# A change to a kernel

A Trainium2 kernel in Tile. Each change is traced through the code before it is run; then its result is given, and at the end why.

## The inputs

From the reference program:

~~~python
D_MODEL = 1024
BATCH = 1
SEQ = 1024
DEPTH = 2
N_MIXERS = 2
N_A_LAYERS = (DEPTH + 1) // 2
N_B_LAYERS = DEPTH // 2
HGRN_EXPAND = 128
HGRN_HEADS = D_MODEL // HGRN_EXPAND
HGRN_HEAD_K = HGRN_EXPAND
HGRN_HEAD_V = D_MODEL // HGRN_HEADS
HGRN_CHUNK = 32
CONV_WIDTH = 31
D_FF = 4 * D_MODEL
DEEPNORM_ALPHA = (2.0 * DEPTH) ** 0.25
DEEPNORM_BETA = (8.0 * DEPTH) ** -0.25
LN_EPS = 1e-5
RMS_EPS = 1e-6
GATE_EPS = 1e-6
kernel_name = "hgrn2_conformer_interleaved_deepnorm"
_drawn_inputs = setup_inputs
def setup_inputs(seed: int = 0) -> dict:
    key = jax.random.key(seed)
    ks = jax.random.split(key, 20)
    D, F, K = D_MODEL, D_FF, CONV_WIDTH
    beta = DEEPNORM_BETA
    def nrm(k, shape, scale):
        return jax.random.normal(k, shape, jnp.float32) * scale
    x = nrm(ks[0], (BATCH, SEQ, D), 1.0)
    ln_mix_g = 1.0 + nrm(ks[1], (DEPTH, D), 0.02)
    ln_mix_b = nrm(ks[2], (DEPTH, D), 0.02)
    ln_ffn_g = 1.0 + nrm(ks[3], (DEPTH, D), 0.02)
    ln_ffn_b = nrm(ks[4], (DEPTH, D), 0.02)
    ffn_w1 = nrm(ks[5], (DEPTH, D, F), D ** -0.5 * beta)
    ffn_w2 = nrm(ks[6], (DEPTH, F, D), F ** -0.5 * beta)
    col_scale = jnp.concatenate([jnp.ones((2 * D,), jnp.float32), jnp.full((D,), beta, jnp.float32),
                                 jnp.ones((D,), jnp.float32)])
    a_w_in = nrm(ks[7], (N_A_LAYERS, D, 4 * D), D ** -0.5) * col_scale
    a_lb_logits = nrm(ks[8], (N_A_LAYERS, D), 0.5)
    a_norm_g = 1.0 + nrm(ks[9], (N_A_LAYERS, D), 0.02)
    a_w_out = nrm(ks[10], (N_A_LAYERS, D, D), D ** -0.5 * beta)
    b_w_pw1 = nrm(ks[11], (N_B_LAYERS, D, 2 * D), D ** -0.5)
    b_b_pw1 = nrm(ks[12], (N_B_LAYERS, 2 * D), 0.02)
    b_w_dw = nrm(ks[13], (N_B_LAYERS, K, D), K ** -0.5)
    b_b_dw = nrm(ks[14], (N_B_LAYERS, D), 0.02)
    b_ln_g = 1.0 + nrm(ks[15], (N_B_LAYERS, D), 0.02)
    b_ln_b = nrm(ks[16], (N_B_LAYERS, D), 0.02)
    b_w_pw2 = nrm(ks[17], (N_B_LAYERS, D, D), D ** -0.5 * beta)
    b_b_pw2 = nrm(ks[18], (N_B_LAYERS, D), 0.02)
    return {"x": x, "ln_mix_g": ln_mix_g, "ln_mix_b": ln_mix_b, "ln_ffn_g": ln_ffn_g, "ln_ffn_b": ln_ffn_b,
            "ffn_w1": ffn_w1, "ffn_w2": ffn_w2,
            "a_w_in": a_w_in, "a_lb_logits": a_lb_logits, "a_norm_g": a_norm_g, "a_w_out": a_w_out,
            "b_w_pw1": b_w_pw1, "b_b_pw1": b_b_pw1, "b_w_dw": b_w_dw, "b_b_dw": b_b_dw,
            "b_ln_g": b_ln_g, "b_ln_b": b_ln_b, "b_w_pw2": b_w_pw2, "b_b_pw2": b_b_pw2}
def setup_inputs(seed=0):
    import zlib
    import numpy as np
    out = dict(_drawn_inputs(seed))
    spreads = {}
    factors = {'a_norm_g': 8.0,
     'b_b_pw1': 8.0,
     'b_b_dw': 7.133,
     'b_ln_g': 8.0,
     'b_ln_b': 8.0,
     'b_b_pw2': 4.16}
    for name, (base, spread) in spreads.items():
        noise = np.random.default_rng([zlib.crc32(name.encode()), seed]).standard_normal(out[name].shape)
        drawn = base * np.exp(spread * noise) if base else spread * noise
        out[name] = __import__('jax').numpy.asarray(drawn.astype(out[name].dtype))
    for name, factor in factors.items():
        out[name] = (out[name] * factor).astype(out[name].dtype)
    return out
~~~

## The kernel

This version passes the check below. Parts that the changes do not touch are left out, as marked.

~~~python
from contextlib import ExitStack
from math import prod
import concourse.bass as bass
import concourse.tile as tile
from concourse import mybir
from concourse.masks import make_identity
F32 = mybir.dt.float32
F32R = mybir.dt.float32r
I32 = mybir.dt.int32
AF = mybir.ActivationFunctionType
ALU = mybir.AluOpType
PSUM = bass.MemoryType.PSUM
P = 128
D = 1024
S = 1024
KB = D // P
H = 8
HT = 512
NTB = HT // P
TAPS = 31
PAD = TAPS - 1
NFC = 8
ALPHA = 4.0 ** 0.25
LN_EPS = 1e-5
RMS_EPS = 1e-6
GATE_EPS = 1e-6
QSCALE = 2.0**-30
NRM, LB, BPW1, BDW, CLG, CLB, TAP = 0, 8, 16, 32, 40, 48, 56
NPAR = TAP + KB * TAPS
KBYTES = 220
NPOOL = 12
SEQ = "P00 P01 P02 P03 P04 P05 P06 P07 P10 P11 P12 P13 N0 P14 F0 P15 P16 S0 P17 UA0 UA1 UA2 UA3 UA4 N1 UA5 F1 UA6 S1 UA7 UB0 UB1 UB2 UB3 UB4 UB5 UB6 UB7"
ORDER = (1, 2, 6, 5, 7, 3, 4)
class Ring:
    def __init__(self, views):
        self.views, self.at = list(views), 0
    def __call__(self):
        self.at += 1
        return self.views[(self.at - 1) % len(self.views)]
class Slots:
    def __init__(self, nc, vector, slots, raws=None, spare=None, rate=0, until=0):
        self.nc, self.vector, self.slots, self.raws = nc, vector, slots, raws
        self.queue, self.todo, self.behind = [], [], []
        self.spare, self.rate, self.until, self.made = spare, rate, until, 0
    def plan(self, aps):
        self.todo.extend(aps)
    def split(self, slot, raw, c=slice(None)):
        self.nc.scalar.copy(out=slot[:, 0, c], in_=raw[:, c])
        self.vector.tensor_tensor(out=slot[:, 1, c], in0=raw[:, c], in1=slot[:, 0, c].bitcast(F32), op=ALU.subtract)
    def load(self, pieces=1):
        src, slot = self.todo.pop(0), self.slots()
        self.queue.append(slot)
        if isinstance(src, tuple):
# ... lines 54 to 58 left out
        if self.behind:
            self.nc.gpsimd.tensor_copy(out=raw[:, :1], in_=self.behind.pop())
        step = 1024 // pieces
        for i in range(pieces):
# ... lines 63 to 70 left out
    def ahead(self, n):
        while self.todo and len(self.queue) < n:
            for _ in self.load():
                pass
    def take(self, n=1):
        self.ahead(n)
        got, self.queue = self.queue[:n], self.queue[n:]
        return got
class Clocked:
    def __init__(self, engine, clock, cost):
        self.engine, self.clock, self.cost = engine, clock, cost
    def __getattr__(self, name):
        op = getattr(self.engine, name)
        def timed(*args, **kw):
            self.clock[0] += self.cost(name, args, kw)
            return op(*args, **kw)
        return timed
WAIT = object()
class Background:
    def __init__(self):
        self.jobs, self.pooled, self.chores = [], [], []
        self.pe, self.dve, self.pool, self.margin, self.hold = [0.0], [0.0], [0.0], 0.0, False
    def pump(self):
        now = self.pe[0] - self.margin
        while True:
            busy = False
            for jobs, clock in ((self.pooled, self.pool), (self.jobs, self.dve)):
                if jobs and clock[0] < now and not (self.hold and clock is self.pool):
                    busy |= self.step(jobs)
            if not busy:
                break
        for clock in (self.pool, self.dve):
            clock[0] = max(clock[0], now)
    @staticmethod
    def step(jobs):
        at = next(jobs[0], jobs)
        if at is jobs:
            jobs.pop(0)
        return at is not WAIT
    def flush(self, job):
        for jobs in (self.pooled, self.jobs):
            while job in jobs:
                self.step(jobs)
    def chore(self):
        if self.chores:
            self.chores.pop(0)()
    def done(self):
        while self.chores:
            self.chore()
def columns(ap):
    return prod(ap.shape[1:])
def vector_cost(name, args, kw):
    return 0.13 + columns(kw["out"] if "out" in kw else args[0]) / 900 if name != "bn_stats" else 0.65
def pool_cost(name, args, kw):
    return 0.1 + columns(kw["out"] if "out" in kw else args[0]) / 410
def tensor_cost(name, args, kw):
    return 0.013 + columns(args[0]) / 2390 if name == "matmul" else 0.112
def body(ctx, tc, d, out):
    nc = tc.nc
    cst = ctx.enter_context(tc.tile_pool(name="cst", bufs=1))
    stat = ctx.enter_context(tc.tile_pool(name="stat", bufs=4))
    dram = ctx.enter_context(tc.tile_pool(name="dram", bufs=1, space=bass.MemoryType.DRAM))
    space = ctx.enter_context(tc.tile_pool(name="space", bufs=1)).ring(KBYTES * 1024)
    banks = ctx.enter_context(tc.tile_pool(name="ps", bufs=1, space=PSUM)).tile([P, 8, HT], F32, name="ps")
    edge = [0]
    def view(kb, shape, dt=F32, name="t"):
        at, top = int(kb * 1024), KBYTES * 1024
        if at < edge[0]:
            if edge[0] < top:
                space.tile([P, (top - edge[0]) // 4], F32, name="gap")
            edge[0] = 0
        if at > edge[0]:
            space.tile([P, (at - edge[0]) // 4], F32, name="gap")
        edge[0] = at + (prod(shape) + 7) // 8 * 32
        return space.tile([P, *shape], dt, name=name)
    def ring(kbs, shape, name, dt=F32):
        return Ring([view(kb, shape, dt, name) for kb in kbs])
    def run(kb, n, size):
        return [kb + i * size for i in range(n)]
    def slots(kbs, name):
        return ring(kbs, (2, 1024), name, F32R)
    def raws(kbs, name="raw"):
        return ring(kbs, (1024,), name)
    def bank(ids):
        return Ring([banks[:, i] for i in ids])
    class Room:
        def __init__(self, parts, want):
            self.rings = {}
            parts = [list(p) for p in parts]
            for name, (shape, n, *dt) in sorted(want.items(), key=lambda w: -prod(w[1][0])):
                kb, at = (prod(shape) + 7) // 8 / 32, []
                for _ in range(n):
                    part = next(p for p in parts if p[1] - p[0] >= kb)
                    at.append(part[0])
                    part[0] += kb
                self.rings[name] = ring(at, shape, name, *dt)
        def __call__(self, name):
            return self.rings[name]()
# ... lines 169 to 173 left out
    def acc():
        return rings["mm"]()
    def aux():
        return rings["aux"]().rearrange("p (a b) -> p a b", a=NTB)
    def product(ps, parts, start=True):
        n = len(parts)
        for i, ((lh, ll), (rh, rl)) in enumerate(parts):
            tensor.matmul(ps, lh, rh, start=start and i == 0, stop=False, skip_group_check=not start)
            tensor.matmul(ps, lh, rl, start=False, stop=False, skip_group_check=not start)
            tensor.matmul(ps, ll, rh, start=False, stop=i == n - 1, skip_group_check=not start)
        bg.chore()
        bg.pump()
    def products(pss, lists):
        n = len(lists[0])
        for i in range(n):
            for ps, parts in zip(pss, lists):
                (lh, ll), (rh, rl) = parts[i]
                tensor.matmul(ps, lh, rh, start=i == 0, stop=False)
                tensor.matmul(ps, lh, rl, start=False, stop=False)
                tensor.matmul(ps, ll, rh, start=False, stop=i == n - 1)
    def two(t, *rest):
        return t[(slice(None), 0) + rest], t[(slice(None), 1) + rest]
    def narrow(w, xt):
        return [(two(w, slice(k * P, (k + 1) * P)), two(xt, k)) for k in range(KB)]
    def wide(xt, t, ws):
        return [(two(xt, k, slice(t * P, (t + 1) * P)), two(ws[k // 2], slice((k % 2) * HT, (k % 2 + 1) * HT))) for k in range(KB)]
    def half_x(kb, name):
        return view(kb, (2, KB, HT), F32R, name)
    par = cst.tile([P, NPAR], F32, name="par")
    ident = cst.tile([P, P], F32, name="ident")
# ... lines 204 to 206 left out
    def load_x(h):
        xt = x0T[h]
        for k in range(0, KB, 2):
            raw = xraw().rearrange("p (a b) -> p a b", a=2)
            nc.sync.dma_start(out=raw, in_=d["xT"][h, :, k : k + 2, :])
            for i in range(2):
                nc.scalar.copy(out=xt[:, 0, k + i, :], in_=raw[:, i])
                vector.tensor_tensor(out=xt[:, 1, k + i, :], in0=raw[:, i], in1=xt[:, 0, k + i, :].bitcast(F32), op=ALU.subtract)
            yield xt
# ... lines 216 to 225 left out
    for _ in load_x(1):
# ... lines 227 to 229 left out
    p1 = Room(
        ((128, 160), (192, 200), (212, KBYTES)),
        {
            "mask": ((3, P), 1), "qn": (wide_t, 2), "kn": (wide_t, 2), "at": (rows, 2), "sq": (wide_t, 1), "q": (wide_t, 2), "k": (wide_t, 2),
            "F": (wide_t, 2), "G": (wide_t, 2), "qd": (wide_t, 2), "kd": (wide_t, 2), "dec": ((NTB,), 2), "kt": (rows, 2), "o": (rows, 1), "state": ((P,), 2),
        },
# ... lines 236 to 240 left out
    nhalf = cst.tile([P, 8], F32, name="nhalf")
    nc.gpsimd.memset(nhalf, -0.5)
    one = cst.tile([P, 1], F32, name="one")
    nc.gpsimd.memset(one, 1.0)
    def power_m_half(dst, src, n):
        nc.gpsimd.tensor_tensor(out=dst, in0=src, in1=nhalf[:, :n], op=ALU.pow)
    lg = par[:, LB : LB + H]
    sm = cst.tile([P, 4, H], F32, name="sm")
    lb, oml = cst.tile([P, H], F32, name="lb"), cst.tile([P, H], F32, name="oml")
# ... lines 250 to 256 left out
    def block_sums(name, layer, c, after):
        t = sums[name, layer, c] = dram.tile([4, P, 1024], F32, name=f"sum_{name}{layer}{c}")
        v, w = t.rearrange("a p n -> p a n"), d[name][layer, c].rearrange("a p n -> p a n")
        nc.sync.dma_start(out=t[0:4:2, 0, 0:1], in_=after)
        nc.sync.dma_start(out=v[:, 0:2], in_=w[:, 0:4:2])
        nc.sync.dma_start(out=v[:, 2:4], in_=w[:, 0:2])
        nc.gpsimd.dma_start(out=v[:, 0:2], in_=w[:, 2:4], accum_op=ALU.add)
        for i in (2, 3):
            nc.gpsimd.dma_start(out=v[:, i], in_=v[:, i - 1], accum_op=ALU.add, max_dma_last_dim=4096)
    to_sum = [(*of, c) for of in (("w1q", 0), ("w2", 0), ("w2", 1)) for c in range(NFC)]
    def form(name, layer, c, i):
        w, t = d[name][layer, c], sums[name, layer, c]
        return {1: w[0], 2: w[1], 6: t[2], 5: t[1], 7: t[0], 3: t[3], 4: w[3]}[i]
    od = [[dram.tile([P, NTB, HT], F32, name=f"od{n}{h}") for h in range(2)] for n in range(2)]
    yn = [[None, None], [None, None]]
    def heads_back(n):
        for half in range(2):
            yn[n][half] = view(64 + 16 * n + 8 * half, (NTB, HT), F32, "yn")
            nc.sync.dma_start(out=yn[n][half], in_=od[n][half])
    def gates(n, half, t, ws):
        if True:
# ... lines 278 to 285 left out
            ss = stat.tile([P, 2, 4], F32, tag="ss", name="ss")
# ... lines 287 to 295 left out
    def ps1(name):
        return banks[:, 7, :P] if name == "pst" else banks[:, rps[name]].rearrange("p (a b) -> p a b", a=NTB)
    mask = p1("mask")
    nc.sync.dma_start(out=mask, in_=d["mask"])
    qn, kn, at = ([p1(n) for _ in range(2)] for n in ("qn", "kn", "at"))
    for t in qn + kn + at:
        nc.gpsimd.memset(t, 0.0)
    count = {"nk": 0, "at": 0}
    vts, carry = {}, {}
    def lr(t, n):
        v = t.rearrange("p (b h n) -> p b h n", h=2, n=n)
        return v[:, :, 0, :], v[:, :, 1, :]
    def last(v, n):
        return v[:, :, n - 1 : n].to_broadcast([P, v.shape[1], n])
    def mul(o, a, b):
        vector.tensor_tensor(out=o, in0=a, in1=b, op=ALU.mult)
    def recurrence(h, half, zq, zf, carry):
        sq = p1("sq")
        nc.scalar.activation(sq, zq, AF.Sigmoid)
        q = p1("q")
        vector.scalar_tensor_tensor(out=q, in0=zq, scalar=QSCALE, in1=sq, op0=ALU.mult, op1=ALU.mult)
        k = p1("k")
        nc.scalar.activation(k, zf, AF.Sigmoid)
        nc.scalar.activation(k, k, AF.Identity, bias=lb[:, h : h + 1], scale=oml[:, h : h + 1])
        yield
        vt, state = vts[h // 4][0], carry[h]
        F = p1("F")
        vector.tensor_scalar(out=F, in0=k, scalar1=GATE_EPS, scalar2=None, op0=ALU.max)
        nc.scalar.activation(k, k, AF.Identity, bias=one, scale=-1.0)
        G = p1("G")
        (f_l, f_r), (g_l, g_r) = lr(F, 1), lr(G, 1)
        nc.scalar.copy(out=g_l, in_=f_r)
        nc.gpsimd.memset(g_r, 1.0)
        mul(f_r, f_r, f_l)
        def double(n):
            (f_l, f_r), (g_l, g_r) = lr(F, n), lr(G, n)
            mul(g_l, g_l, last(f_r, n))
            mul(f_r, f_r, last(f_l, n))
        double(2)
        (f_l, f_r), (g_l, g_r) = lr(F, 4), lr(G, 4)
        qd = p1("qd")
        kd = p1("kd")
        (q_l, q_r), (k_l, k_r) = lr(q, 4), lr(k, 4)
        vector.reciprocal(lr(qd, 4)[0], g_l)
        mul(lr(qd, 4)[0], q_l, lr(qd, 4)[0])
        mul(lr(qd, 4)[1], q_r, f_r)
        mul(lr(kd, 4)[0], k_l, g_l)
        vector.reciprocal(lr(kd, 4)[1], f_r)
        mul(lr(kd, 4)[1], k_r, lr(kd, 4)[1])
        A = at[count["at"] % 2]
        count["at"] += 1
        pd = ps1("pd")
        for c in range(NTB):
            tensor.matmul(pd[:, c, :], kd[:, c * P : (c + 1) * P], qd[:, c * P : (c + 1) * P], start=True, stop=True)
        def put(i, ps):
            vector.copy_predicated(A, mask[:, i : i + 1, :].to_broadcast([P, NTB, P]).bitcast(I32), ps)
        put(0, pd)
        double(4)
        pc = None
        for n in (8, 16, 32, 64):
            i = count["nk"] % 2
            count["nk"] += 1
            mul(lr(qn[i], n)[1], lr(q, n)[1], lr(F, n)[1])
            mul(lr(kn[i], n)[0], lr(k, n)[0], lr(G, n)[0])
            if n == 8:
                pe = ps1("pe")
            elif n == 16:
                pc = ps1("pc")
            for c in range(NTB):
                if n <= 16:
                    tensor.matmul(
                        (pe if n == 8 else pc)[:, c, :], kn[i][:, c * P : (c + 1) * P], qn[i][:, c * P : (c + 1) * P], start=True, stop=True
                    )
                else:
                    for s in range(0, P, 2 * n):
                        tensor.matmul(
                            pc[s : s + n, c, s + n : s + 2 * n],
                            kn[i][:, c * P + s : c * P + s + n],
                            qn[i][:, c * P + s + n : c * P + s + 2 * n],
                            start=True,
                            stop=True,
                        )
            if n == 8:
                put(1, pe)
            double(n)
        put(2, pc)
        mul(q, q, F)
        mul(k, k, G)
        dec = p1("dec")
        nc.scalar.copy(out=dec, in_=F.rearrange("p (c n) -> p c n", n=P)[:, :, P - 1])
        pk = ps1("pd")
        for c in range(NTB):
            tensor.transpose(pk[:, c, :], k[:, c * P : (c + 1) * P], ident)
        kt = p1("kt")
        nc.scalar.copy(out=kt, in_=pk)
        po = ps1("po")
        for c in range(NTB):
            vc = vt[:, half * NTB + c, (h % 4) * P : (h % 4 + 1) * P]
            if state is None:
                tensor.matmul(po[:, c, :], A[:, c, :], vc, start=True, stop=True)
            else:
                tensor.matmul(po[:, c, :], A[:, c, :], vc, start=True, stop=False)
                tensor.matmul(po[:, c, :], q[:, c * P : (c + 1) * P], state, start=False, stop=True)
            if half == 1 and c == NTB - 1:
                break
            pst = ps1("pst")
            tensor.matmul(pst, kt[:, c, :], vc, start=True, stop=True)
            new = p1("state")
            if state is None:
                vector.tensor_copy(out=new, in_=pst)
            else:
                vector.scalar_tensor_tensor(out=new, in0=state, scalar=dec[:, c : c + 1], in1=pst, op0=ALU.mult, op1=ALU.add)
            state = new
        o = p1("o")
        nc.scalar.activation(o, po, AF.Copy, scale=1.0 / QSCALE)
        nc.sync.dma_start(out=od[h // 4][half][:, :, h % 4 * P : (h % 4 + 1) * P], in_=o)
        for _ in range(2 if (2 * h + half) % 3 else 1):
            if to_sum:
                block_sums(*to_sum.pop(0), o[:2, 0, :1])
        carry[h] = state
        yield
    def values(n, tb):
        if tb == 0:
            vts[n] = vs(), wv.take(4)
        vt, ws = vts[n]
        ps = acc()
        half, t = divmod(tb, NTB)
        product(ps, wide(x0T[half], t, ws))
        nc.scalar.copy(out=vt[:, tb, :], in_=ps)
    more = iter(range(2 * NTB))
    for h in range(H):
        if h == 4:
            heads_back(0)
            wg = wv.take(4)
        wq, wf = wa.take(2)
        wa.ahead(2)
        carry[h] = None
        for half in range(2):
            zs = [acc(), acc()]
            if h == half == 0:
                products(zs, [narrow(w, x0T[half]) for w in (wq, wf)])
            else:
                for ps, w in zip(zs, (wq, wf)):
                    product(ps, narrow(w, x0T[half]))
            steps = recurrence(h, half, zs[0], zs[1], carry)
            next(steps)
            if h == 0:
                for tb in range(NTB):
                    values(0, half * NTB + tb)
                if half == 1:
                    wv.ahead(4)
            next(steps)
            for _ in range({1: 2, 2: 1, 3: 1}.get(h, 0)):
                values(1, next(more))
                if h == half + 2 == 3:
                    wv.ahead(4)
            if h >= 4:
                gates(0, *divmod(2 * (h - 4) + half, NTB), wg)
    def split(hi, lo, ps, scale=None):
        if scale is None:
            nc.scalar.copy(out=hi, in_=ps)
            vector.tensor_tensor(out=lo, in0=ps, in1=hi.bitcast(F32), op=ALU.subtract)
        else:
            nc.scalar.activation(hi, ps, AF.Copy, scale=scale)
            vector.scalar_tensor_tensor(out=lo, in0=ps, scalar=scale, in1=hi.bitcast(F32), op0=ALU.mult, op1=ALU.subtract)
    def vec(kb, name, layer):
        t = view(kb, (D,), F32, name)
        nc.sync.dma_start(out=t, in_=d[name][layer].partition_broadcast(P))
        return t
    def gain(kb, name, layer):
        return vec(kb, f"{name}_g", layer), vec(kb + 4, f"{name}_b", layer)
    def half_stats(bs, yt, j):
        vector.bn_stats(bs[:, j], yt[:, j * HT : (j + 1) * HT])
    def rstd_of(bs):
        mv = stat.tile([P, 5], F32, tag="mv", name="mv")
        vector.bn_aggr(mv[:, 0:2], bs)
        vector.tensor_scalar(out=mv[:, 2:3], in0=mv[:, 1:2], scalar1=LN_EPS, scalar2=None, op0=ALU.add)
        power_m_half(mv[:, 3:4], mv[:, 2:3], 1)
        return mv
    def moments(yt, behind=None):
        bs = stat.tile([P, 2, 6], F32, tag="bs", name="bs")
        if behind is not None:
            nc.gpsimd.tensor_copy(out=bs[:, 0, :1], in_=behind)
            nc.gpsimd.tensor_copy(out=bs[:, 1, :1], in_=behind)
        for j in range(2):
            half_stats(bs, yt, j)
        mv = rstd_of(bs)
        return mv[:, 0:1], mv[:, 3:4]
    def act_norm(yt, g, b, junk):
        m = stat.tile([P, 5], F32, tag="mv", name="mv")
        nc.scalar.activation(junk, yt, AF.Copy, accum_out=m[:, 0:1])
        vector.tensor_scalar(out=m[:, 1:2], in0=m[:, 0:1], scalar1=-1.0 / D, scalar2=None, op0=ALU.mult)
        nc.scalar.activation(junk, yt, AF.Square, bias=m[:, 1:2], accum_out=m[:, 2:3])
        vector.tensor_scalar(out=m[:, 3:4], in0=m[:, 2:3], scalar1=1.0 / D, scalar2=LN_EPS, op0=ALU.mult, op1=ALU.add)
        power_m_half(m[:, 4:5], m[:, 3:4], 1)
        vector.scalar_tensor_tensor(out=yt, in0=yt, scalar=m[:, 1:2], in1=g, op0=ALU.add, op1=ALU.mult)
        vector.scalar_tensor_tensor(out=yt, in0=yt, scalar=m[:, 4:5], in1=b, op0=ALU.mult, op1=ALU.add)
    def norm(yt, g, b, behind=None):
        mu, rs = moments(yt, behind)
        vector.scalar_tensor_tensor(out=yt, in0=yt, scalar=mu, in1=g, op0=ALU.subtract, op1=ALU.mult)
        vector.scalar_tensor_tensor(out=yt, in0=yt, scalar=rs, in1=b, op0=ALU.mult, op1=ALU.add)
    def turn(yt, xt, t, k0, nk):
        for k in range(0, nk, 4):
            pt = aux()
            for j in range(4):
                tensor.transpose(pt[:, j, :], yt[:, (k0 + k + j) * P : (k0 + k + j + 1) * P], ident)
            split(xt[:, 0, k : k + 4, t * P : (t + 1) * P], xt[:, 1, k : k + 4, t * P : (t + 1) * P], pt)
    def keep(half, t, src):
        nc.sync.dma_start(out=kept[half][t], in_=src)
    kept = [dram.tile([NTB, P, D], F32, name=f"kept{h}") for h in range(2)]
    hf = [[{i: dram.tile([P, 1024], F32, name=f"hf{l}_{c}_{i}") for i in ORDER} for c in range(NFC)] for l in range(2)]
    ha = [dram.tile([P, 2048], F32, name=f"ha{c}") for c in range(NFC)]
    ready = {}
    ahead = [("wpw1", (j, i)) for j in range(KB) for i in (1, 0)] + [("wpw2", (n, k)) for n in range(2) for k in range(4)] + [("w1", (i,)) for i in range(24)]
    def blocks(name, layer, c):
        return [d[name][layer, c, q] for q in range(4)]
    def forms_of(x, out, only=(5, 6, 7, 4)):
        t = {i: out(i) for i in only}
        if 5 in only:
            vector.tensor_tensor(out=t[5], in0=x[0][0], in1=x[0][1], op=ALU.subtract)
            vector.scalar_tensor_tensor(out=t[6], in0=t[5], scalar=-1.0, in1=x[1][1], op0=ALU.mult, op1=ALU.subtract)
        if 7 in only:
            vector.tensor_tensor(out=t[7], in0=x[1][1], in1=x[0][1], op=ALU.subtract)
        if 4 in only:
            vector.scalar_tensor_tensor(out=t[4], in0=t[6], scalar=-1.0, in1=x[1][0], op0=ALU.mult, op1=ALU.subtract)
        return t
    wb = Slots(nc, vector, slots(run(128, 4, 8), "wb"), rraw)
    p2 = Room(((212, KBYTES),), {"sg": (wide_t, 2), "sq2": (wide_t, 2)})
    rings["mm"] = bank((0, 1, 2, 5, 6, 7))
    heads_back(1)
    wb.plan([d["wout"][0, i] for i in range(4)])
    wa.plan([d["wg"][1, i] for i in range(4)] + [d["wout"][1, i] for i in range(4)])
    wa.ahead(4)
    wb.ahead(4)
    ws = wa.take(4)
    oT = x0T
    for half in range(2):
        for t in range(NTB):
            gates(1, half, t, ws)
        for h in range(H):
            pt = aux()
            for t in range(NTB):
                tensor.transpose(pt[:, t, :], yn[h // 4][half][:, t, h % 4 * P : (h % 4 + 1) * P], ident)
            split(oT[half][:, 0, h, :], oT[half][:, 1, h, :], pt.rearrange("p a b -> p (a b)"), par[:, NRM + h : NRM + h + 1])
    wa.ahead(4)
    g, b = gain(192, "ln_mix", 0)
    y = [view(160 + 16 * h, (NTB, D), F32, "y") for h in range(2)]
    for half in range(2):
        nc.sync.dma_start(out=y[half], in_=d["x"][half * HT : (half + 1) * HT].rearrange("(t p) c -> p t c", p=P))
    ws = [wb.take(4), wa.take(4)]
    ts, t4s = ring(run(200, 2, 2), wide_t, "t"), ring(run(212, 4, 2), wide_t, "t4")
    early = [Slots(nc, vector, slots((204,), "fw"), raws((0,))), Slots(nc, vector, slots((112, 120), "fw"), raws((96, 100)))]
    early.append(Slots(nc, vector, slots((144,), "fw"), raws((152,))))
    xf = {i: view(kb, (2, 4, HT), F32R, f"x1f{i}") for i, kb in ((6, 0), (5, 16), (3, 32), (1, 64), (2, 80), (7, 96), (4, 128))}
    early[0].plan(blocks("w1q", 0, 0)[:1])
    early[1].plan([blocks("w1q", 0, 0)[1], blocks("w1q", 0, 1)[0]])
    early[2].plan(blocks("w1q", 0, 1)[1:2])
    yb = [[[y[n][:, t, k * HT : (k + 1) * HT] for n in range(2)] for k in range(2)] for t in range(NTB)]
    tt = {}
    def x1_form(t, i, src=None, k=0):
        turn(tt[t][i] if src is None else src, xf[i], t, k, 4)
    def x1_block(half, t):
        norm(y[half][:, t, :], g, b)
        if half == 0:
            bg.chores += [lambda: x1_form(t, 1, y[0][:, t, :]), lambda: x1_form(t, 2, y[0][:, t, :], 4)]
            return
        tt[t] = forms_of(yb[t], lambda i: (t4s if i == 4 else ts)(), (5, 6, 4))
        keep(0, t, y[0][:, t, :])
        if t < NTB - 1:
            bg.chores += [lambda: x1_form(t, 6), lambda: x1_form(t, 5)]
    for half in range(2):
        for t in range(NTB):
            for n in range(2):
                ps = acc()
                product(ps, wide(oT[half], t, ws[n]))
                yv = y[half][:, t, n * HT : (n + 1) * HT]
                vector.scalar_tensor_tensor(out=yv, in0=yv, scalar=ALPHA, in1=ps, op0=ALU.mult, op1=ALU.add)
            if half == 1 and t == 0:
                early[0].ahead(1)
            x1_block(half, t)
    for e in early[1:]:
        e.ahead(2)
    def store(layer, c, i, q, src):
        dst = hf[layer][c][i].rearrange("p (q h n) -> p q h n", q=2, h=2)
        nc.sync.dma_start(out=dst if q is None else dst[:, q], in_=src)
    class Up:
        def __init__(self):
            self.zs, self.ws = bank((0, 1, 2, 5)), bank((6, 7))
            self.c = ring(run(56, 4, 2), wide_t, "c")
            self.hr = ring(run(168, 2, 8), (2, 2, HT), "hr")
            self.t = ring(run(184, 4, 2), (2, 256), "ht")
            self.of = {}
        def put(self, hr, m, n, t, src, scale):
            nc.scalar.activation(t, src, AF.Relu, scale=scale)
            nc.scalar.activation(hr[:, m, n], t, AF.Square)
        def settle(self, c):
            for q in range(2):
                self.first(self.of[c], q)
        def first(self, u, q):
            u["h", q] = self.hr()
            self.put(u["h", q], 0, 0, u[1, q], u[1, q], 1.0)
        def form(self, c, i, f, copies=None, late=False):
            u = self.of.setdefault(c, {})
            for q in range(2):
                parts = [(two(f, slice((q * 4 + k) * P, (q * 4 + k + 1) * P)), two(xf[i], k)) for k in range(4)]
                if i == 1:
                    u["z", q] = self.zs()
                if i in (2, 5):
                    u["w", q] = self.ws()
                ps = u["w" if i in (2, 5, 3) else "z", q]
                product(ps, parts, i in (1, 2, 5))
                if i in (1, 6, 5):
                    t = u[i, q] = (copies or self.c)()
                    nc.scalar.copy(out=t, in_=ps)
                elif i == 4:
                    self.put(u["h", q], 1, 0, self.c(), ps, -1.0)
                else:
                    t = u[{2: 1, 7: 5, 3: 6}[i], q]
                    vector.tensor_tensor(out=t, in0=t, in1=ps, op=ALU.add)
                    if i == 2:
                        if not late:
                            self.first(u, q)
                        continue
                    m, n, scale = {7: (1, 1, -1.0), 3: (0, 1, 1.0)}[i]
                    self.put(u["h", q], m, n, t, t, scale)
            if i == 4:
                for q in range(2):
                    b = [[u["h", q][:, k, :, n * 256 : (n + 1) * 256] for n in range(2)] for k in range(2)]
                    t = {i: self.t() for i in (5, 6, 7, 4)}
                    forms_of(b, lambda i: t[i])
                    for i, src in ((1, b[0][0]), (2, b[1][0]), (3, b[1][1]), *t.items()):
                        store(0, c, i, q, src)
                del self.of[c]
    def up_half(layer, c, half, w, st, xt):
        hr = st["hr"]()
        mine = hr if half == 0 else hr[:, :, 1]
        if half == 1:
            nc.sync.dma_start(out=hr[:, :, 0], in_=ha[c].rearrange("p (a n) -> p a n", n=256))
        for j in range(4):
            (w1,) = w.take(1)
            ps = acc()
            product(ps, narrow(w1, xt))
            w.ahead(3)
            r = st["r"]()
            nc.scalar.activation(r, ps, AF.Relu)
            at = slice(j % 2 * 4 + j // 2, j % 2 * 4 + j // 2 + 3, 2)
            nc.scalar.activation(mine[:, at], r.rearrange("p (a n) -> p a n", a=2), AF.Square)
        if half == 0:
            nc.sync.dma_start(out=ha[c].rearrange("p (a n) -> p a n", n=256), in_=hr)
            return
        b = [[hr[:, k * 4 + n * 2 : k * 4 + n * 2 + 2] for n in range(2)] for k in range(2)]
        t = {i: st["t"]() for i in (5, 6, 7, 4)}
        forms_of(b, lambda i: t[i])
        for i, src in ((1, b[0][0]), (2, b[1][0]), (3, b[1][1]), *t.items()):
            store(layer, c, i, None, src)
    def plan_down(layer, fw, fh):
        fw.plan([form("w2", layer, c, i) for i in ORDER for c in range(NFC)])
        fh.plan([hf[layer][c][i] for i in ORDER for c in range(NFC)])
    def down_all(y, fw, fh, after, then=None):
        z, w = [banks[:, gi] for gi in range(4)], [banks[:, 4 + gi] for gi in range(4)]
        place = {1: (0, 0, ALU.add), 2: (0, 0, ALU.add), 6: (0, 1, ALU.add), 5: (1, 1, ALU.subtract), 7: (1, 1, ALU.subtract)}
        place.update({3: (0, 1, ALU.add), 4: (1, 0, ALU.subtract)})
        def one(gi, i, f, h, start=False):
            half, tb = divmod(gi, 2)
            def tok(q):
                return slice(q * HT + half * 256 + tb * P, q * HT + half * 256 + (tb + 1) * P)
            parts = [(two(hp, tok(q)), two(fp, slice(q * HT, (q + 1) * HT))) for fp, hp in zip(f, h) for q in range(2)]
            product((w if i in (2, 5, 3) else z)[gi], parts, start)
        def into(gi, i):
            half, tb = divmod(gi, 2)
            m, n, op = place[i]
            yv = y[half][:, n * 2 + tb, m * HT : (m + 1) * HT]
            vector.tensor_tensor(out=yv, in0=yv, in1=(w if i in (2, 5, 3) else z)[gi], op=op)
        for i in ORDER:
            for c in range(NFC if i != 4 else 2):
                f, h = fw.take(), fh.take()
                fw.ahead(4)
                fh.ahead(4)
                for gi in range(4):
                    one(gi, i, f, h, c == 0 and i in (1, 2, 5))
                    if c == NFC - 1:
                        into(gi, i)
            if i == 3:
                rings["aux"] = bank((4, 5))
                rows = [lambda gi=gi: after(gi // 2, 2 + gi % 2) for gi in range(4)]
                for _ in range(2 if then else 4):
                    rows.pop(0)()
        f, h = fw.take(NFC - 2), fh.take(NFC - 2)
        for gi in range(4):
            for c in range(0, NFC - 2, 2):
                one(gi, 4, f[c : c + 2], h[c : c + 2])
            into(gi, 4)
            if gi == 0:
                rings["aux"] = bank((0, 4))
            if gi == 1 and then:
                then()
            end = after(gi // 2, gi % 2)
            if gi == 1:
                while rows:
                    rows.pop(0)()
            if end:
                end()
    hold, staged = [], []
    def spare(after):
# ... lines 700 to 702 left out
        now = stat.tile([P, 2, 4], F32, tag="ss", name="ss")[:, 0, :1]
        nc.vector.tensor_copy(out=now, in_=after)
        if staged:
            key = staged.pop()
            nc.scalar.copy(out=slot[:, 0].bitcast(F32R), in_=raw)
            vector.tensor_tensor(out=slot[:, 1].bitcast(F32R), in0=raw, in1=slot[:, 0], op=ALU.subtract)
            ready[key] = tuple(dram.tile([P, 1024], F32, name=f"ready{len(ready)}_{i}") for i in range(2))
            for i in range(2):
                nc.sync.dma_start(out=ready[key][i], in_=slot[:, i])
        if ahead:
            name, at = ahead.pop(0)
            nc.gpsimd.tensor_copy(out=raw[:, :1], in_=now)
            nc.sync.dma_start(out=raw, in_=d[name][at])
            staged.append((name, at))
    t7s = ring((48, 50), wide_t, "t7")
    fw = Slots(nc, vector, slots((144, 152, 48, 112, 120), "fw"), raws(run(192, 4, 4) + run(160, 2, 4)), spare, 5, 50)
    fw.plan([form("w1q", 0, c, i) for c in range(NFC) for i in ORDER[2 if c < 2 else 0 :]])
    up = Up()
    def x1_late(t):
        turn(y[1][:, t, :], xf[3], t, 4, 4)
        tt[t].update(forms_of(yb[t], lambda i: t7s(), (7,)))
        x1_form(t, 7)
        keep(1, t, y[1][:, t, :])
# ... lines 726 to 735 left out
    up.ws = bank((6, 7, 3, 4))
    for c in range(NFC):
        for i in ORDER[2 if c < 2 else 0 :]:
            (f,) = fw.take(1)
# ... lines 740 to 750 left out
    for half in range(2):
# ... lines 752 to 756 left out
    def to_conv(half, t):
        def normed():
            if half or t % 2:
                norm(y[half][:, t, :], g, b, x2T[0][:, 1, KB - 1, 2 * P - 1 : 2 * P].bitcast(F32) if half else None)
            else:
                act_norm(y[half][:, t, :], g, b, fw.raws())
            keep(half, t, y[half][:, t, :])
        if half == 0:
            normed()
        else:
            bg.chores.append(normed)
        bg.chores.append(lambda: turn(y[half][:, t, :], x2T[half], t, 0, KB))
    wa = Slots(nc, vector, slots([192, 200, 208, 96, 104, 176], "wa"), raws(run(20, 3, 4)))
    steps = [(w[:-1], int(w[-1])) for w in SEQ.split()]
    def plan_conv():
        for op, i in steps:
            if op in ("P0", "P1"):
                wa.plan([ready["wpw1", (i, 1)], ready["wpw1", (i, 0)]])
            elif op == "S":
                wa.plan([ready["wpw2", (n, k)] for n in range(2) for k in range(4)])
            elif op[0] == "U":
                wa.plan([ready.get(("w1", (4 * i + j,)), d["w1"][4 * i + j]) for j in range(4)])
        wa.ahead(2)
# ... lines 780 to 782 left out
    rings["mm"] = bank((1, 5, 2, 6))
    stA = {"hr": ring(run(0, 2, 8), (8, 256), "ha"), "r": ring(run(16, 2, 2), wide_t, "r")}
    big = Room(((144, 176), (216, 220)), {"u": ((PAD + HT,), 6), "r": (wide_t, 2), "cb": (wide_t, 4), "prod": (wide_t, 3), "z": (wide_t, 2), "halo": ((KB, PAD), 1)})
    cvs = bank((3, 7))
# ... lines 787 to 813 left out
    def tap(j, i):
        return par[:, TAP + j * TAPS + i : TAP + j * TAPS + i + 1]
# ... lines 816 to 822 left out
            gate[0] = None
        for k in range(TAPS - NPOOL, TAPS):
            first = k == TAPS - NPOOL
            tp = cb if first else big("prod")
            nc.scalar.activation(tp, u[:, k : k + HT], AF.Copy, scale=tap(j, k))
            if not first:
                pool.tensor_tensor(out=cb, in0=cb, in1=tp, op=ALU.add)
                yield
    def convolve(half, j, u, sums, other):
        ca = cvs()
        if gate[1]:
            nc.vector.tensor_copy(out=ca[:, :1], in_=gate[1].pop())
        nc.scalar.activation(ca, u[:, :HT], AF.Identity, bias=par[:, BDW + j : BDW + j + 1], scale=tap(j, 0))
        for i in range(1, TAPS - NPOOL):
            if i == 6:
                while late:
                    late.pop(0)()
            vector.scalar_tensor_tensor(out=ca, in0=u[:, i : i + HT], scalar=tap(j, i), in1=ca, op0=ALU.mult, op1=ALU.add)
            yield
        bg.flush(other)
        cb = sums["cb"]
        vector.tensor_tensor(out=cb, in0=ca, in1=cb, op=ALU.add)
        yield
        def back():
            pt = aux()
            for t in range(NTB):
                tensor.transpose(pt[:, t, :], cb[:, t * P : (t + 1) * P], ident)
            nc.scalar.copy(out=ct[half][:, :, j * P : (j + 1) * P], in_=pt)
            turned[0] += 1
            if j % 4 == 3:
                if j == 3:
                    cs[half] = stat.tile([P, NTB, 2, 6], F32, tag="cs", name="cs", bufs=1)
                for t in range(NTB):
                    half_stats(cs[half][:, t], ct[half][:, t, :], j // 4)
        late.append(back)
    def normalise(half):
        for job in conv[KB * half : KB * half + KB]:
            bg.flush(job)
        while late:
            late.pop(0)()
        mv = stat.tile([P, NTB, 5], F32, tag="mv4", name="mv", bufs=2)
        for t in range(NTB):
            vector.bn_aggr(mv[:, t, 0:2], cs[half][:, t])
        vector.tensor_scalar(out=mv[:, :, 2:3], in0=mv[:, :, 1:2], scalar1=LN_EPS, scalar2=None, op0=ALU.add)
        nc.gpsimd.tensor_tensor(out=mv[:, :, 3:4], in0=mv[:, :, 2:3], in1=nhalf[:, :NTB].rearrange("p (a b) -> p a b", b=1), op=ALU.pow)
        vector.scalar_tensor_tensor(out=mv[:, :, 4:5], in0=mv[:, :, 0:1], scalar=-1.0, in1=mv[:, :, 3:4], op0=ALU.mult, op1=ALU.mult)
        for n in range(2):
            for t in range(NTB):
                cv = ct[half][:, t, n * HT : (n + 1) * HT]
                if n == 0 and t % 2:
                    vector.tensor_scalar(out=cv, in0=cv, scalar1=mv[:, t, 3:4], scalar2=mv[:, t, 4:5], op0=ALU.mult, op1=ALU.add)
                else:
                    nc.scalar.activation(cv, cv, AF.Identity, bias=mv[:, t, 4:5], scale=mv[:, t, 3:4])
    def finish(half):
        st = sT[half]
        def one(j):
            pt = rings["aux"]()
            for t in range(NTB):
                tensor.transpose(pt[:, t * P : (t + 1) * P], ct[half][:, t, j * P : (j + 1) * P], ident)
            z = big("z")
            sg = big("r")
            gj, bj = par[:, CLG + j : CLG + j + 1], par[:, CLB + j : CLB + j + 1]
            nc.scalar.activation(sg, pt, AF.Sigmoid, bias=bj, scale=gj)
            nc.scalar.activation(z, pt, AF.Identity, bias=bj, scale=gj)
            vector.tensor_tensor(out=z, in0=z, in1=sg, op=ALU.mult)
            split(st[:, 0, j, :], st[:, 1, j, :], z)
            if j == KB - 1:
                for t in range(NTB):
                    nc.sync.dma_start(out=ct[half][:, t, :], in_=kept[half][t])
        bg.chores += [lambda j=j: (one(j), one(j + 1)) for j in range(0, KB, 2)]
    def second(half):
        y = ct[half]
        bp2 = vec(184, "b_pw2", 0)
        for t in range(NTB):
            vector.scalar_tensor_tensor(out=y[:, t, :], in0=y[:, t, :], scalar=ALPHA, in1=bp2, op0=ALU.mult, op1=ALU.add)
        if half == 1:
            x3T[1] = half_x(144, "xc")
        xt = x3T[half]
        g, b = gain(184, "ln_mix", 1)
        def back(t):
            turn(y[:, t, :], xt, t, 0, KB)
            nc.scalar.activation(y[:, t, :], y[:, t, :], AF.Copy, scale=ALPHA)
        for n, t in ((n, t) for n in range(2) for t in range(NTB)):
            if t == 0:
                w = wa.take(4)
                wa.ahead(2)
            ps = acc()
            product(ps, wide(sT[half], t, w))
            yv = y[:, t, n * HT : (n + 1) * HT]
            vector.tensor_tensor(out=yv, in0=yv, in1=ps, op=ALU.add)
            if n == 1:
                norm(y[:, t, :], g, b)
                bg.chores.append(lambda t=t: back(t))
    for op, i in steps:
        if op + str(i) in ("P10", "S0", "S1", "UA0", "UB0"):
            bg.done()
        bg.hold = op in ("N", "F", "S") or bg.hold and op == "P1"
        if op == "S":
            gate[:] = sT[i][:, 1, KB - 1, :1].bitcast(F32), [ct[i][:, NTB - 1, :1]] * 2
            wa.behind = [gate[0]] * (3 if i == 0 else 0)
        bg.margin = 1e3 if op == "S" else 5.0 if op in ("N", "F") else 0.0 if op != "P1" else bg.margin
        if op in ("P0", "P1"):
            pointwise(int(op[1]), i)
        elif op == "N":
            normalise(i)
        elif op == "F":
            finish(i)
        elif op == "S":
            second(i)
        elif op == "UA":
            up_half(1, i, 0, wa, stA, x3T[0])
        else:
            if i == 0:
                wa.raws = raws((184, 188))
                stB = {"hr": ring(run(0, 2, 16), (8, 2, 256), "hb"), "r": ring(run(128, 2, 2), wide_t, "r"), "t": ring(run(112, 4, 4), (2, 2, 256), "ht")}
            if i == NFC - 1:
                fw = Slots(nc, vector, slots([64, 72, 144, 152, 200, 208, 112], "dw"), raws([132, 136, 140, 104, 108, 176], "dr"))
                fh = Slots(nc, vector, slots([80, 88, 160, 168, 96, 16, 24], "dh"))
                plan_down(1, fw, fh)
                fw.ahead(2)
                fh.ahead(2)
            up_half(1, i, 1, wa, stB, x3T[1])
    y = ct
    g, b = gain(120, "ln_ffn", 1)
    junk = view(8, (1024,), F32, "junk")
    def last_norm(half, t):
        yt, r0 = y[half][:, t, :], half * HT + t * P
        if (half, t) not in ((1, 0), (1, 1)):
            act_norm(yt, g, b, junk)
            nc.sync.dma_start(out=out[r0 : r0 + P, :], in_=yt)
            return
        mu, rs = moments(yt)
        def end():
            for n in range(2):
                c = slice(n * HT, (n + 1) * HT)
                vector.scalar_tensor_tensor(out=yt[:, c], in0=yt[:, c], scalar=mu, in1=g[:, c], op0=ALU.subtract, op1=ALU.mult)
                vector.scalar_tensor_tensor(out=yt[:, c], in0=yt[:, c], scalar=rs, in1=b[:, c], op0=ALU.mult, op1=ALU.add)
                nc.sync.dma_start(out=out[r0 : r0 + P, c], in_=yt[:, c])
        return end
    down_all(y, fw, fh, last_norm)
def _layout(inputs):
    import numpy as np
    i = {k: np.asarray(v) for k, v in inputs.items()}
    c = np.ascontiguousarray
    x = i["x"][0]
    r = {"x": c(x), "xT": c(x.reshape(2, HT, KB, P).transpose(0, 3, 2, 1))}
    w = i["a_w_in"][0]
    def cols(m, n):
        return m.reshape(KB, P, n, P).transpose(2, 1, 0, 3)
    def wide(m):
        return m.reshape(4, 2, P, 2, HT).transpose(3, 0, 2, 1, 4)
    r["wqf"] = c(np.stack([cols(w[:, :D], H), cols(w[:, D : 2 * D], H)], 1)).reshape(H, 2, P, 1024)
    r["wv"] = c(wide(w[:, 2 * D : 3 * D])).reshape(2, 4, P, 1024)
    r["wg"] = c(wide(w[:, 3 * D :])).reshape(2, 4, P, 1024)
    r["wout"] = c(wide(i["a_w_out"][0])).reshape(2, 4, P, 1024)
    r["wpw2"] = c(wide(i["b_w_pw2"][0])).reshape(2, 4, P, 1024)
    p = i["b_w_pw1"][0]
    r["wpw1"] = c(np.stack([cols(p[:, :D], KB), cols(p[:, D:], KB)], 1)).reshape(KB, 2, P, 1024)
    r["w1"] = c(cols(i["ffn_w1"][1], 32)).reshape(32, P, 1024)
    w1 = i["ffn_w1"][:1].reshape(1, 2, 4, P, NFC, 2, 2, P)
    r["w1q"] = c(w1.transpose(0, 4, 6, 1, 3, 5, 2, 7)).reshape(1, NFC, 4, P, 1024)
    w2 = i["ffn_w2"].reshape(2, NFC, 2, 2, P, 2, HT)
    r["w2"] = c(w2.transpose(0, 1, 5, 3, 4, 2, 6)).reshape(2, NFC, 4, P, 1024)
    def chan(v):
        return v.reshape(-1, P).T
    r["par"] = c(
        np.concatenate(
            [chan(i[n][0]) for n in ("a_norm_g", "a_lb_logits", "b_b_pw1", "b_b_dw", "b_ln_g", "b_ln_b")]
            + [i["b_w_dw"][0].reshape(TAPS, KB, P).transpose(2, 1, 0).reshape(P, KB * TAPS)],
            1,
        )
    )
    s, t = np.arange(P)[:, None], np.arange(P)[None, :]
    m = np.zeros((P, 3, P), np.float32)
    m[:, 0] = (s // 8 == t // 8) & (s <= t)
    m[:, 1] = (s // 16 == t // 16) & (s // 8 < t // 8)
    m[:, 2] = s // 16 < t // 16
    r["mask"] = m
    for n in ("ln_mix_g", "ln_mix_b", "ln_ffn_g", "ln_ffn_b"):
        r[n] = c(i[n])
    r["b_pw2"] = c(i["b_b_pw2"])
    return r
def kernel(**inputs):
    import concourse.bacc as _bacc
    from concourse.bass_utils import run_bass_kernel_spmd as _run
    nc = _bacc.Bacc("TRN2", target_bir_lowering=False, num_devices=1, dynamic_dma_scratch_size=1024)
    arrays, aps = {}, {}
    for name, a in _layout(inputs).items():
        arrays[f"in_{name}_dram"] = a
        aps[name] = nc.dram_tensor(f"in_{name}_dram", a.shape, mybir.dt.from_np(a.dtype), kind="ExternalInput").ap()
    out = nc.dram_tensor("out_0_dram", (S, D), F32, kind="ExternalOutput").ap()
    with tile.TileContext(nc, schedule_with_timeline_sim=True) as tc, ExitStack() as ctx:
        body(ctx, tc, aps, out)
    r = _run(nc, [arrays], core_ids=[0])
    return r.results[0]["out_0_dram"].reshape(1, S, D)
~~~

## The check

Each version is built for the chip and then run in the instruction-level simulator with its race detector on. The run must end, and the outputs must be finite and agree with the reference within bounds. A version can fail by a data race, a semaphore race, a deadlock, NaN or inf, wrong values, a read of memory that it has not written, or a refusal by the build. The simulator fills memory that was never written with NaN and refuses most reads of bytes that still belong to an earlier tile. Tile gives a tile its slot at its first write; tiles of one tag take their slots in the order in which the code first writes them, while other ready work may be reordered; a deadlock over slots is found when the kernel is built. The race detector takes semaphore waits and drains, with what follows from them, as order. Queue order serves between TensorE's matmuls and transposes, except in the row-tile case below; on another engine it does not order a compute instruction's write after an earlier compute instruction's read, whatever the distance. It also counts as data races, when nothing orders them, two engines on one PSUM bank and 32-partition quadrant, reads included; two matmuls from different row tiles of one tiling mode into one bank and quadrant; and two Pool instructions in which different Q7 cores both read or both write the same 16 partitions, the cores being counted from each operand's start partition. A wait on an engine's compute instruction covers its earlier compute instructions. Most reads of SBUF or PSUM bytes last written under another tensor's name are refused, padding included.

## Change 1, to the kernel above

~~~diff
--- before.py
+++ after.py
@@ -409,9 +409,7 @@
         o = p1("o")
         nc.scalar.activation(o, po, AF.Copy, scale=1.0 / QSCALE)
         nc.sync.dma_start(out=od[h // 4][half][:, :, h % 4 * P : (h % 4 + 1) * P], in_=o)
-        for _ in range(2 if (2 * h + half) % 3 else 1):
-            if to_sum:
-                block_sums(*to_sum.pop(0), o[:2, 0, :1])
+        block_sums(*to_sum.pop(0), o[:2, 0, :1])
         carry[h] = state
         yield
     def values(n, tb):
@@ -572,6 +570,8 @@
                 vector.scalar_tensor_tensor(out=yv, in0=yv, scalar=ALPHA, in1=ps, op0=ALU.mult, op1=ALU.add)
             if half == 1 and t == 0:
                 early[0].ahead(1)
+            if t % 2:
+                block_sums(*to_sum.pop(0), y[half][:2, t, :1])
             x1_block(half, t)
     for e in early[1:]:
         e.ahead(2)
@@ -935,13 +935,15 @@
             if i == 0:
                 wa.raws = raws((184, 188))
                 stB = {"hr": ring(run(0, 2, 16), (8, 2, 256), "hb"), "r": ring(run(128, 2, 2), wide_t, "r"), "t": ring(run(112, 4, 4), (2, 2, 256), "ht")}
-            if i == NFC - 1:
+            if i == NFC - 2:
                 fw = Slots(nc, vector, slots([64, 72, 144, 152, 200, 208, 112], "dw"), raws([132, 136, 140, 104, 108, 176], "dr"))
                 fh = Slots(nc, vector, slots([80, 88, 160, 168, 96, 16, 24], "dh"))
                 plan_down(1, fw, fh)
                 fw.ahead(2)
                 fh.ahead(2)
             up_half(1, i, 1, wa, stB, x3T[1])
+            if to_sum:
+                block_sums(*to_sum.pop(0), stB["hr"].views[stB["hr"].at % 2][:2, 0, 0, :1])
     y = ct
     g, b = gain(120, "ln_ffn", 1)
     junk = view(8, (1024,), F32, "junk")
~~~

### Trace

1. Hunks in order.
- Hunk 1, `recurrence`: one unguarded `block_sums(*to_sum.pop(0), o[:2, 0, :1])` per call replaces one or two guarded ones. It touches `to_sum`, `sums` and the DRAM tiles `sum_*`.
- Hunk 2, output-projection loop: a `block_sums` on odd `t`, anchored on `y[half][:2, t, :1]`.
- Hunk 3a: the creation of `fw` and `fh`, `plan_down(1, fw, fh)` and both `ahead(2)` move from `i == NFC - 1` (7) to `i == NFC - 2` (6). It touches `form`, `sums`, `hf[1]` and the views "dw", "dr", "dh".
- Hunk 3b: one guarded `block_sums` after each `up_half(1, i, 1, ...)`, anchored on a view of `stB["hr"]`.

2. The list. `to_sum` holds 24 entries: 0-7 `("w1q", 0, c)`, 8-15 `("w2", 0, c)`, 16-23 `("w2", 1, c)`. In the old code `2*h + half` runs 0..15, six values are multiples of 3, so 6 + 10×2 = 26 tries cover 24 entries, the guard absorbing the last two. All sums existed after the head loop.

3. Hunk 1 by hand. The call for (h=0, half=0) pops entry 0, (3, 1) pops entry 7, (7, 1) pops entry 15. Can the unguarded pop meet an empty list? Sixteen pops from 24 leave eight. `fw.plan([form("w1q", 0, c, i) ...])` needs entries 0-7, and layer 0's `w2` forms need 8-15; all are made inside the head loop. The removed calls took with them only their read of `o`, which the remaining call still makes.

4. Hunk 2 by hand. The trips (0,1), (0,3), (1,1), (1,3) pop entries 16-19, that is `("w2", 1, 0..3)`. The anchor `y[half][:2, t, :1]` has shape [2, 1], matching `t[0:4:2, 0, 0:1]`. It is an SBUF source, legal for `nc.sync.dma_start`. Its bytes were written by the load from `d["x"]` and by the `scalar_tensor_tensor` just above, under the name `y`. The next writer is `norm(y[half][:, t, :], g, b)` in `x1_block`, on the same tile, so Tile's access history gives the write-after-read wait. Four entries remain: `("w2", 1, 4..7)`.

5. Hunk 3b by hand. `SEQ` ends `UB0 ... UB7`, and the pop follows `up_half` in each trip. UB0 pops c=4, UB1 c=5, UB2 c=6, UB3 c=7, and from UB4 the guard skips.

6. Do the sums exist when `plan_down` runs? `form` evaluates `sums[name, layer, c]` at once for all c in 0..7. At the head of UB6 all eight `("w2", 1, c)` keys are set, the last at the end of UB3, so the lookup succeeds. The first loads are `w[0]` of c=0 and c=1, plain inputs.

7. Which view does the 3b anchor read? `Ring.__call__` does `self.at += 1` and returns `views[(self.at - 1) % 2]`. In UB0 `hr = st["hr"]()` returns `views[0]` and leaves `at` at 1. The anchor is `views[at % 2]` = `views[1]`, the other view. `stB` is created in this same trip by `run(0, 2, 16)`: `views[0]` at 0-16 KiB, `views[1]` at 16-32 KiB, each (8, 2, 256) fp32. The first write of `views[1]` is `dma_start(out=hr[:, :, 0], in_=ha[c]...)` in UB1. So at the end of UB0 the DMA `out=t[0:4:2, 0, 0:1], in_=after` reads element [0, 0, 0] on partitions 0-1 of a tile that no earlier line has written. The bytes at 16 KiB were last written under an older name: `stA["r"]` is `run(16, 2, 2)`, written by `activation(r, ps, AF.Relu)` in the UA steps. `to_sum` is non-empty there (four left), so the guard lets the read through. In UB1 `at` is 2 and the anchor is `views[0]`, written in UB0; UB2 and UB3 likewise read the previous trip's view. Only UB0 is faulty. The value is later overwritten by `v[:, 0:2]`, but the read itself is what the check refuses.

8. Hunk 3a, are the moved views free? "dh" includes 16 and 24 KiB, which overlap `views[1]`, and UB7 (`at` 7→8) uses `views[1]`; "dw" at 112 overlaps `stB["t"]` (112-128), at 200 and 208 overlaps `wa` slots. Slots are taken at first write, and `ahead(2)` writes only "dw" 64, 72, "dr" 132, 136 and "dh" 80, 88. Those miss `stB["r"]` (128-132) and `x3T[1]` (144-176). Whether 64-96 KiB is free by UB6 rests on the places of `x3T[0]`, `ct` and `sT`, which are left out, as is part of `load`.

9. What does `fh.ahead(2)` read? `hf[1][0][1]` and `hf[1][1][1]`, stored by `store(layer, c, i, None, src)` in UB0 and UB1, well before UB6. That move closes.

10. Weighing. Steps 3, 4, 6 and 9 close on printed lines. Step 8 is possible only and comes in UB6 or later. Step 7 holds on every schedule and comes first, at the end of UB0: a DMA reads `views[1]` before any write to it, over bytes of the tile "r". The builder could object to a read of a tile without a first write; the Trainium skill does not say. The forecast is a failure by a read of unwritten memory still held by another tile.

Verdict before the run: it reads memory that it has not written, or goes out of bounds (chance of passing: 5 in 100).

### Result

The version failed with a data race.

~~~text
RaceCondition: Single-core race (core 0)
READ(hb_12399) without proper synchronization with prior op WRITE(x0T_96) which is DVE instruction #2, but this READ is only synchronized with DVE instructions through #0. The current op is SDMA packets on HWDGE queue of SP (qSPDynamicHW) engines 0,1 (#16 on engine 0).
Prior Instruction I-103 : DVE TensorTensor wait:S[Activation_49]>=2 out=[dt.float32r@x0T_96_set+4096:[[8192, 128], [1, 512]]] in=[dt.float32@raw_74_set:[[1024, 128], [1, 512]], dt.float32@x0T_96_set:[[8192, 128], [1, 512]]] op=AluOpType.subtract  update:S[DVE_49]++1
Current Instruction I-12534 :  SP DMACopy wait:S[DMAHW0_49]>=32 out=[dt.float32@sum_w214_12533_set:[[262144, 2], [1, 1]]] in=[dt.float32@hb_12399_set:[[4096, 2], [1, 1]]] queue=qSPDynamicHW mode=Copy oob_is_err=True cce_op=AluOpType.bypass single_packet=False ant_dge_precooked=True  update:S[DMAHW0_49]+=16
~~~

## Trying a fix

Step 7 found it: `hb_12399` is `views[1]`, unwritten at UB0; `sum_w214_12533` is `("w2", 1, 4)`, UB0's sum; I-12534 is its anchor DMA. The prior writer named is I-103 on `x0T_96`, not step 7's `stA["r"]`. A repair must anchor on the view just filled.

~~~diff
--- before.py
+++ after.py
@@ -944,5 +944,5 @@
             up_half(1, i, 1, wa, stB, x3T[1])
             if to_sum:
-                block_sums(*to_sum.pop(0), stB["hr"].views[stB["hr"].at % 2][:2, 0, 0, :1])
+                block_sums(*to_sum.pop(0), stB["hr"].views[(stB["hr"].at - 1) % 2][:2, 0, 0, :1])
     y = ct
     g, b = gain(120, "ln_ffn", 1)
~~~

With `(at - 1) % 2`, UB0 to UB3 read the view that their own `up_half` took. The `ha[c]` DMA has written element [0, 0, 0] of it, so Tile orders the read behind that write, and the ring's next write of the view behind the read. No tile or byte is added. The remaining risk is hunk 3a: views at 64-96 and 132-140 KiB are first written at UB6, and part of the layout is left out. A pass is likely. Chance of passing: 88 in 100.

The patched version passed the check.

The run confirms the index: a wait on the view's own writer removes the race, and no second fault showed in the patched version (not run on a chip). The patch cures the fault. It gives up the previous trip's view as the anchor in UB1 to UB3, so each sum now waits for its own trip's `ha[c]` load. All hunks passed together; none was proven alone. The "must" before the patch is too strict: by the code, starting the four sums at UB1 with the previous trip's view would also give each read an earlier writer, and all four would still be formed before UB6 (not run).

## Why change 1 failed

Two rules decide the case. The check takes only semaphore waits, drains and what follows from them as order for this DMA against VectorE. Tile, for tiles placed by offset that overlap, makes a tile's first write wait for the last use of the tiles written earlier on its bytes. A read before any write of its own tile gets neither that wait nor one on a writer. The wait that the DMA did carry, `S[DMAHW0_49]>=32`, covered no VectorE instruction past #0.

In the passing kernel the same anchor DMA read `o`, just written by `activation(o, po, ...)`, which gave it a wait.

By the code, only the checker objects (not run on a chip). The two values land in blocks 0 and 2 of `t`, and the loads into `v[:, 0:2]` and `v[:, 2:4]` overwrite them.

The trace in hindsight. Step 7 found the faulty line, but step 10 placed the read "at the end of UB0" and classed it as "a read of unwritten memory still held by another tile". Step 7 also puts the read "at the end of UB0", says that the read itself "is what the check refuses", and takes `stA["r"]` for the last writer of the bytes, which fits only the order of the printed code: the message names `x0T_96`, whose placement is in left-out lines. Both steps took the place in the code for the time of execution, and neither listed the DMA's waits. Nothing ties the read to UB0 or orders it after other tiles' writes to those bytes, so the check reported a race.

Step 7's "overwritten by `v[:, 0:2]`" covers block 0 only; block 2 is overwritten through `v[:, 2:4]`.

The counts in steps 2 to 6 hold. The early creation questioned in step 8 (`i == NFC - 2`) also stands in the patched version and did not fail the check there.

To carry over. When a change makes an instruction read a ring view chosen by index arithmetic, run the counter for the first trip and name the line that wrote that view. A read with no earlier writer has no data wait, so check it as a race against other tiles' writes to those bytes, not only as an unwritten read.
